# A change to a kernel

A Trainium2 kernel in Tile. Each change is traced through the code before it is run; then its result is given, and at the end why.

## The inputs

From the reference program:

~~~python
D_MODEL = 1024
BATCH = 1
SEQ = 1024
DEPTH = 1
EPS = 1e-6
CONV_WIDTH = 4
N_BRANCHES = 3
GMLP_WIDTH = D_MODEL
GMLP_GROUPS = 8
GMLP_GROUP_DIM = GMLP_WIDTH // GMLP_GROUPS
GMLP_CHUNK = 128
LRU_WIDTH = D_MODEL
LRU_HEADS = 8
LRU_HEAD_DIM = LRU_WIDTH // LRU_HEADS
LRU_C = 8.0
SSD_WIDTH = D_MODEL
SSD_HEAD_DIM = 64
SSD_HEADS = SSD_WIDTH // SSD_HEAD_DIM
SSD_GROUPS = 4
SSD_HEADS_PER_GROUP = SSD_HEADS // SSD_GROUPS
SSD_STATE = 128
SSD_CHUNK = 128
SSD_CONV_DIM = SSD_WIDTH + 2 * SSD_GROUPS * SSD_STATE
MLP_HIDDEN = 4 * D_MODEL
GMLP_IN = 2 * GMLP_WIDTH
LRU_IN = 2 * LRU_WIDTH
SSD_IN = SSD_WIDTH + SSD_CONV_DIM + SSD_HEADS
GATE_IN = N_BRANCHES * D_MODEL
D_IN = GMLP_IN + LRU_IN + SSD_IN + GATE_IN
SPLIT_POINTS = (GMLP_IN,
                GMLP_IN + LRU_IN,
                GMLP_IN + LRU_IN + SSD_WIDTH,
                GMLP_IN + LRU_IN + SSD_WIDTH + SSD_CONV_DIM,
                GMLP_IN + LRU_IN + SSD_IN)
~~~

The reference program's inputs, by name, type and shape:

~~~text
x: float32 [1, 1024, 1024]
norm_mix_g: float32 [1, 1024]
w_in: float32 [1, 1024, 10256]
b_gate: float32 [1, 3, 1024]
gmlp_ln_g: float32 [1, 1024]
gmlp_ln_b: float32 [1, 1024]
gmlp_w_s: float32 [1, 8, 128, 128]
gmlp_b_s: float32 [1, 8, 128]
lru_conv_w: float32 [1, 4, 1024]
lru_conv_b: float32 [1, 1024]
lru_w_r: float32 [1, 8, 128, 128]
lru_b_r: float32 [1, 1024]
lru_w_i: float32 [1, 8, 128, 128]
lru_b_i: float32 [1, 1024]
lru_lambda: float32 [1, 1024]
ssd_conv_w: float32 [1, 4, 2048]
ssd_conv_b: float32 [1, 2048]
ssd_dt_bias: float32 [1, 16]
ssd_a_log: float32 [1, 16]
ssd_d: float32 [1, 16]
ssd_norm_g: float32 [1, 1024]
w_branch_a: float32 [1, 1024, 1024]
w_branch_b: float32 [1, 1024, 1024]
w_branch_c: float32 [1, 1024, 1024]
w_out: float32 [1, 1024, 1024]
norm_mlp_g: float32 [1, 1024]
w_mlp_up: float32 [1, 1024, 4096]
w_mlp_down: float32 [1, 4096, 1024]
final_norm_g: float32 [1024]
~~~

## The kernel

This version passes the check below. Parts that the changes do not touch are left out, as marked.

~~~python
from contextlib import ExitStack
import concourse.bass as bass
import concourse.tile as tile
from concourse import mybir
from concourse._compat import with_exitstack
from concourse.masks import make_identity
F32 = mybir.dt.float32
F32R = mybir.dt.float32r
I32 = mybir.dt.int32
AF = mybir.ActivationFunctionType
ALU = mybir.AluOpType
ENG = mybir.EngineType
IN_ORDER = {ENG.PE, ENG.Activation}
P = 128
T = 1024
D = 1024
KD = D // P
NCH = T // P
HF = 512
EPS = 1e-6
GELU_C = 0.044715
GELU_S = 0.7978845608028654
C_U, C_V, C_XB, C_GATE, C_Z, C_XBC, C_DT, C_G = 0, 1024, 2048, 3072, 4096, 5120, 7168, 7184
VBLOCKS = ((678, 346, False), (0, 340, True), (340, 338, False))
SPACER = 32
WARM = 18
AHEAD = 2
@with_exitstack
def trunk_kernel(ctx: ExitStack, tc: tile.TileContext, x, norm_mix_g, w_in, b_gate, gmlp_ln_g, gmlp_ln_b,
# ... lines 30 to 36 left out
    base = ctx.enter_context(tc.tile_pool(name="base", bufs=1))
    wp = ctx.enter_context(tc.tile_pool(name="w", bufs=6))
    rawp = ctx.enter_context(tc.tile_pool(name="raw", bufs=2))
    small = ctx.enter_context(tc.tile_pool(name="small", bufs=1))
    auxp = ctx.enter_context(tc.tile_pool(name="auxps", bufs=4, space=bass.MemoryType.PSUM))
    wide = ExitStack()
    first = ExitStack()
    rowsp = first.enter_context(tc.tile_pool(name="rowsps", bufs=4, space=bass.MemoryType.PSUM))
    dram = ctx.enter_context(tc.tile_pool(name="scratch", bufs=1, space=bass.MemoryType.DRAM))
    normed = ExitStack()
    xp = normed.enter_context(tc.tile_pool(name="xn", bufs=16, side="right"))
    acts = ExitStack()
    pools = [acts.enter_context(tc.tile_pool(name="act", bufs=15))]
    mixers, vectors = ExitStack(), ExitStack()
    halfp = mixers.enter_context(tc.tile_pool(name="half", bufs=16))
    lrup = vectors.enter_context(tc.tile_pool(name="lruw", bufs=1))
    const = vectors.enter_context(tc.tile_pool(name="const", bufs=1))
    uid = [0]
    def nm(s):
        uid[0] += 1
        return f"{s}_{uid[0]}"
    def act(shape=(P, T), dt=F32):
        return pools[0].tile(list(shape), dt, tag="act", name=nm("a"))
    def half_(shape=(P, HF), dt=F32):
        return halfp.tile(list(shape), dt, tag="half", name=nm("h"))
    def aux():
        return auxp.tile([P, HF], F32, tag="aux", name=nm("aux"))
    def sm(n, tag, dt=F32, bufs=None):
        return small.tile([P, n], dt, tag=tag, name=nm(tag), bufs=bufs)
    sm(SPACER, "spacer")
    tt = nc.vector.tensor_tensor
    stt = nc.vector.scalar_tensor_tensor
    ts = nc.vector.tensor_scalar
    actv = nc.scalar.activation
    mm = nc.tensor.matmul
    def hsl(h):
        return slice(h * HF, h * HF + HF)
    def v_load(bi, k2, pool):
        c0, n, has_dt = VBLOCKS[bi]
        raw = pool.tile([P, 2, HF], F32, tag="raw", name=nm("raw")) if pool else act((P, 2, HF))
        rsl = slice(k2 * 256, k2 * 256 + 256)
        nc.sync.dma_start(out=raw[:, :, :n], in_=w_in[rsl, C_V + c0:C_V + c0 + n].rearrange("(k p) e -> p k e", p=P))
        if has_dt:
            nc.sync.dma_start(out=raw[:, :, n:n + 16], in_=w_in[rsl, C_DT:C_DT + 16].rearrange("(k p) e -> p k e", p=P))
        return raw
    def rsqrt_col(dst, v, scale, e):
        nh, r, q = sm(1, "rsq_v", bufs=2), sm(1, "rsq_r", bufs=2), sm(1, "rsq_q", bufs=2)
        ts(out=r, in0=v, scalar1=scale, scalar2=e, op0=ALU.mult, op1=ALU.add)
        ts(out=nh, in0=r, scalar1=-0.5, scalar2=None, op0=ALU.mult)
        ts(out=r.bitcast(I32), in0=r.bitcast(I32), scalar1=-0.5, scalar2=float(0x5F3759DF), op0=ALU.mult, op1=ALU.add)
        for i in range(3):
            stt(out=q, in0=r, scalar=nh, in1=r, op0=ALU.mult, op1=ALU.mult)
            stt(out=(dst if i == 2 else r), in0=q, scalar=1.5, in1=r, op0=ALU.add, op1=ALU.mult)
    def rsqrt_cols(dst, v, scale, e):
        n = v.shape[-1]
        nh, r, q = (sm(4, f"rsqn_{i}")[:, :n] for i in "vrq")
        ts(out=r, in0=v, scalar1=scale, scalar2=e, op0=ALU.mult, op1=ALU.add)
        ts(out=nh, in0=r, scalar1=-0.5, scalar2=None, op0=ALU.mult)
        ts(out=r.bitcast(I32), in0=r.bitcast(I32), scalar1=-0.5, scalar2=float(0x5F3759DF), op0=ALU.mult, op1=ALU.add)
        gtt, gts = nc.gpsimd.tensor_tensor, nc.gpsimd.tensor_scalar
        for i in range(3):
            gtt(out=q, in0=r, in1=r, op=ALU.mult)
            gtt(out=q, in0=q, in1=nh, op=ALU.mult)
            gts(out=q, in0=q, scalar1=1.0, scalar2=1.5, op0=ALU.mult, op1=ALU.add)
            gtt(out=(dst if i == 2 else r), in0=q, in1=r, op=ALU.mult)
    def split(dst_hi, dst_lo, src, eng=None, cast=None):
        if cast:
            cast.tensor_copy(out=dst_hi, in_=src)
        else:
            actv(dst_hi, src, AF.Copy)
        (eng or nc.vector).tensor_tensor(out=dst_lo, in0=src, in1=dst_hi.bitcast(F32), op=ALU.subtract)
    class Pairs:
        def __init__(self, *new):
            self.t, self.new = {}, new
        def tile(self, part, half, kp):
            if (part, half, kp) not in self.t:
                self.t[part, half, kp] = self.new[half % len(self.new)]((P, 2, 4, P), F32R)
            return self.t[part, half, kp]
        def rhs(self, part, k, half):
            return self.tile(part, half, k // 2)[:, k % 2]
        def tok(self, part, k, c):
            return self.tile(part, c // 4, k // 2)[:, k % 2, c % 4]
    class Whole:
        def __init__(self, hi, lo):
            self.p = (hi, lo)
        def rhs(self, part, k, half):
            return self.p[part][k][:, hsl(half)]
    def transpose_rows(row):
        ps = [rowsp.tile([P, HF], F32, tag="rps", name=nm("rps")) for _ in range(2)]
        for k in range(KD):
            nc.tensor.transpose(out=ps[k // 4][:, k % 4 * P:(k % 4 + 1) * P], in_=row[:, k * P:(k + 1) * P], identity=ident)
        return ps
    def x_high(ps, c, q):
        for k in range(4 * q, 4 * q + 4):
            actv(X.tok(0, k, c), ps[q][:, k % 4 * P:(k % 4 + 1) * P], AF.Identity, scale=g2c[:, k:k + 1])
    def x_low(ps, c, q):
        for k in range(4 * q, 4 * q + 4):
            stt(out=X.tok(1, k, c), in0=ps[q][:, k % 4 * P:(k % 4 + 1) * P], scalar=g2c[:, k:k + 1],
                in1=X.tok(0, k, c).bitcast(F32), op0=ALU.mult, op1=ALU.subtract)
    def w_pair(in_w):
        if not in_w:
            return act((P, 2, HF), F32R), act((P, 2, HF), F32R)
        return [wp.tile([P, 2, HF], F32R, tag="w", name=nm("wb")) for _ in range(2)]
# ... lines 140 to 155 left out
    X = Pairs(lambda shape, dt_: xp.tile(list(shape), dt_, tag="xn", name=nm("xn")))
    def load_rows(rws, parts):
        r = 0
        for a in parts:
            nc.sync.dma_start(out=rws[r:r + a.shape[0], :P], in_=a)
            r += a.shape[0]
    def columns(name, rws, n, pool=const):
        ps = aux()
        nc.tensor.transpose(out=ps[:, :n], in_=rws[:n, :P], identity=ident[:n, :n])
        cols = pool.tile([P, n], F32, name=name)
        nc.vector.tensor_copy(out=cols, in_=ps[:, :n])
        return cols
    def rows_of(a):
        return a.rearrange("(n p) -> n p", p=P)
# ... lines 170 to 173 left out
        stt(out=na, in0=v, scalar=-1.0, in1=v, op0=ALU.mult, op1=ALU.min)
        actv(na, na, AF.Exp)
        ts(out=z, in0=na, scalar1=2.0, scalar2=None, op0=ALU.add)
        nc.vector.reciprocal(out=z, in_=z)
        tt(out=z, in0=na, in1=z, op=ALU.mult)
        tt(out=z2, in0=z, in1=z, op=ALU.mult)
        ts(out=p, in0=z2, scalar1=2.0 / 17, scalar2=2.0 / 15, op0=ALU.mult, op1=ALU.add)
# ... lines 181 to 183 left out
        tt(out=p, in0=p, in1=z, op=ALU.mult)
        stt(out=dst, in0=v, scalar=0.0, in1=p, op0=ALU.max, op1=ALU.add)
    def gelu2(dst, ps, w):
        sq = act()[:, :w]
        actv(sq, ps, AF.Square)
        stt(out=sq, in0=sq, scalar=1.0 / GELU_C, in1=ps, op0=ALU.add, op1=ALU.mult)
        actv(sq, sq, AF.Tanh, scale=GELU_S * GELU_C)
        stt(out=dst, in0=sq, scalar=1.0, in1=ps, op0=ALU.add, op1=ALU.mult)
    dtb = const.tile([P, 16], F32, name="dtb")
    al = const.tile([P, 16], F32, name="al")
    dtr = const.tile([P, NCH, 16], F32, name="dtr")
    dcol = const.tile([P, 8], F32, name="dcol")
    bs = const.tile([P, 8, P], F32, name="bs")
    wT = const.tile([P, 8, P], F32, name="wT")
    acs = const.tile([P, P], F32, name="acs")
    nacs = const.tile([P, P], F32, name="nacs")
    v2 = [None] * NCH
    v_raw = [[None] * 4 for _ in VBLOCKS]
    def v_matmuls(bi, wk, c, ps, ks):
        c0, n, has_dt = VBLOCKS[bi]
        nt = n + (16 if has_dt else 0)
        for k in ks:
            for i, (a, w) in enumerate(((0, 0), (0, 1), (1, 0))):
                mm(ps[:, :nt], X.tok(a, k, c), wk[k][w], start=(k == 0 and i == 0), stop=(k == KD - 1 and i == 2))
    def v_chunk(bi, wk, c):
        c0, n, has_dt = VBLOCKS[bi]
        nt = n + (16 if has_dt else 0)
        ps = aux()
        v_matmuls(bi, wk, c, ps, range(KD))
        gelu2(v2[c][:, c0:c0 + n], ps[:, :n], n)
        if has_dt:
            tt(out=dtr[:, c, :], in0=ps[:, n:nt], in1=dtb, op=ALU.add)
    def v_block(bi, wk):
        for c in range(NCH):
            v_chunk(bi, wk, c)
    def gelu_in(c):
        c0, n, _ = VBLOCKS[0]
        ps, sq = v_ps[c], act()[:, :n]
        actv(sq, ps[:, :n], AF.Square)
        stt(out=sq, in0=sq, scalar=1.0 / GELU_C, in1=ps[:, :n], op0=ALU.add, op1=ALU.mult)
        return sq
    def gelu_out(c, sq):
        c0, n, _ = VBLOCKS[0]
        actv(sq, sq, AF.Tanh, scale=GELU_S * GELU_C)
        stt(out=v2[c][:, c0:c0 + n], in0=sq, scalar=1.0, in1=v_ps[c][:, :n], op0=ALU.add, op1=ALU.mult)
    with tc.manual_schedule():
        rows, v_ps, xt = [], [None] * NCH, [None] * NCH
        def row_load(c):
            rows.append(act())
            nc.sync.dma_start(out=rows[c], in_=x[c * P:(c + 1) * P, :])
# ... lines 234 to 244 left out
        ident = base.tile([P, P], F32, name="ident")
        make_identity(nc, ident)
        ones = base.tile([P, P], F32, name="ones")
        nc.vector.memset(ones, 1.0)
        tri = const.tile([P, P], F32, name="tri")
        nc.gpsimd.affine_select(out=tri, in_=ones, pattern=[[1, P]], compare_op=ALU.is_ge, fill=0.0,
                                base=0, channel_multiplier=-1)
        g2c = base.tile([P, 2 * KD], F32, name="g2c")
        eps4 = base.tile([P, 1], F32, name="eps4")
# ... lines 254 to 256 left out
        def row_sum(c):
            actv(v2[NCH - 1], rows[c], AF.Square, accum_out=ss[:, c:c + 1])
        def row_root(a, b):
            (rsqrt_cols if a else rsqrt_col)(rs[:, a:b], ss[:, a:b], 1.0 / D, EPS)
        def row_scale(c, pool=False):
            if pool:
                nc.gpsimd.tensor_scalar(out=rows[c], in0=rows[c], scalar1=rs[:, c:c + 1], scalar2=0.0, op0=ALU.mult, op1=ALU.add)
            else:
                ts(out=rows[c], in0=rows[c], scalar1=rs[:, c:c + 1], scalar2=None, op0=ALU.mult)
        def v_start(c, ks):
            if ks[0] == 0:
                v_ps[c] = aux()
            v_matmuls(0, wv0, c, v_ps[c], ks)
# ... lines 270 to 351 left out
    mainp = wide.enter_context(tc.tile_pool(name="mainps", bufs=2, space=bass.MemoryType.PSUM))
    va = columns("va", acs, P, base)
    BG, LNG, LNB, LCB, LBR, LBI, LAM, SNG, SCB, LCW = 0, 24, 32, 40, 48, 56, 64, 72, 80, 96
    vb = columns("vb", nacs, 64)
    vh = base.tile([P, P], F32, name="vh")
    ts(out=vh, in0=va, scalar1=0.5, scalar2=None, op0=ALU.mult)
    scw = const.tile([P, 64], F32, name="scw")
    ts(out=scw, in0=vb, scalar1=0.5, scalar2=None, op0=ALU.mult)
    nlam = const.tile([P, 8], F32, name="nlam")
    ts(out=nlam, in0=va[:, LAM:LAM + 8], scalar1=-1.0, scalar2=None, op0=ALU.mult)
    spl = const.tile([P, 8], F32, name="spl")
    softplus(spl, nlam)
    s1 = const.tile([P, 8], F32, name="s1")
    ts(out=s1, in0=spl, scalar1=-2.0, scalar2=None, op0=ALU.mult)
    s2 = const.tile([P, 8], F32, name="s2")
    ts(out=s2, in0=spl, scalar1=-4.0, scalar2=None, op0=ALU.mult)
    wps = [aux() for _ in range(2)]
    for i in range(8):
# ... lines 370 to 375 left out
    for q in range(2):
# ... lines 377 to 379 left out
        for i in range(4):
            g = q * 4 + i
            stt(out=bs[:, g, :], in0=ps[:, i * P:(i + 1) * P], scalar=vh[:, LNB + g:LNB + g + 1], in1=bs[:, g, :], op0=ALU.mult, op1=ALU.add)
    wv2 = v_weights(2)
    v_block(1, wv1)
    sub = ALU.subtract
    def w4(shape=(P, T), dt=F32):
        return wp.tile(list(shape), dt, tag="w", name=nm("wt"))
    def r4(shape=(P, T), dt=F32):
        return rawp.tile(list(shape), dt, tag="raw", name=nm("rt"))
    def seventh(ps, lhs, rhs, new):
        n = 0
        for kk in range(4):
            for l, r in ((0, 0), (0, 1), (1, 0)):
                mm(ps, lhs[l][kk], rhs[r][kk], start=(new and n == 0), stop=(n == 11), skip_group_check=not new)
                n += 1
    class Weights:
        def __init__(self, src, col, new):
            self.new = new
            self.a, self.b = r4((P, KD, P)), act((P, KD, P))
            for t, c0 in ((self.a, col), (self.b, col + P)):
                nc.sync.dma_start(out=t, in_=src[:, c0:c0 + P].rearrange("(k p) e -> p k e", p=P))
            self.op = {}
        def both(self, names, t):
            hi, lo = self.new((P, KD, P), F32R), self.new((P, KD, P), F32R)
            split(hi, lo, t)
            for i, n in enumerate(names):
                self.op[n] = [[p[:, 4 * i + kk, :] for kk in range(4)] for p in (hi, lo)]
        def cast1(self):
            self.both(("A11", "A12"), self.a)
        def sums1(self):
            self.s12, self.s34 = act((P, KD, P)), act((P, KD, P))
            tt(out=self.s12[:, 0:4], in0=self.b[:, 0:4], in1=self.b[:, 4:8], op=ALU.add)
            tt(out=self.s34[:, 0:4], in0=self.a[:, 0:4], in1=self.b[:, 0:4], op=sub)
        def sums2(self):
            tt(out=self.s12[:, 4:8], in0=self.s12[:, 0:4], in1=self.a[:, 0:4], op=sub)
            tt(out=self.s34[:, 4:8], in0=self.a[:, 4:8], in1=self.s12[:, 4:8], op=sub)
        def cast12(self):
            self.both(("S1", "S2"), self.s12)
        def cast34(self):
            self.both(("S3", "S4"), self.s34)
        def cast22(self):
            t = act((P, KD, P), F32R)
            split(t[:, 0:4], t[:, 4:8], self.b[:, 4:8])
            self.op["A22"] = [[t[:, 4 * p + kk, :] for kk in range(4)] for p in range(2)]
    def wtile(src):
        raw = rawp.tile([P, KD, P], F32, tag="raw", name=nm("raw"))
        nc.sync.dma_start(out=raw, in_=src.rearrange("(k p) e -> p k e", p=P))
        hi = wp.tile([P, KD, P], F32R, tag="w", name=nm("wh"))
        lo = wp.tile([P, KD, P], F32R, tag="w", name=nm("wl"))
        actv(hi, raw, AF.Copy)
        actv(lo, hi.bitcast(F32), AF.Copy, scale=-1.0)
        nc.gpsimd.dma_start(out=lo, in_=raw, accum_op=ALU.add)
        return hi, lo
    queue, ready, pending = [], [], []
    def unit(src, a, post):
        queue.append((src, a, post))
    def later(gen):
        pending.append(gen)
    def step():
        for g_ in list(pending):
            try:
                next(g_)
            except StopIteration:
                pending.remove(g_)
    def ahead(n):
        while len(ready) < min(n, len(queue)):
            ready.append(wtile(queue[len(ready)][0]))
    def product(ps, w, a, halves=(0, 1)):
        n = 0
        for k in range(KD):
            for wi, ai in ((0, 0), (0, 1), (1, 0)):
                for h in halves:
                    mm(ps[:, hsl(h)], w[wi][:, k, :], a.rhs(ai, k, h), start=(n == 0), stop=(n == 3 * KD - 1))
                n += 1
    def one_unit():
        ahead(AHEAD + 1)
        src, a, post = queue.pop(0)
        w = ready.pop(0)
        ps = mainp.tile([P, T], F32, tag="ps", name=nm("ps"))
        product(ps, w, a)
        post(ps)
        step()
    def run():
        while queue:
            one_unit()
    def unit_in(col, post):
        unit(w_in[:, col:col + P], X, post)
    def conv(dst, ps, taps, bias):
        actv(dst, ps, AF.Identity, scale=taps[3], bias=bias)
        for j in (1, 2, 3):
            stt(out=dst[:, j:], in0=ps[:, :T - j], scalar=taps[3 - j], in1=dst[:, j:], op0=ALU.mult, op1=ALU.add)
    yd = {b: dram.tile([KD, P, T], F32, name=f"y{b}_d") for b in "abc"}
    gd = [dram.tile([KD, P, T], F32, name=f"g{b}_d") for b in range(3)]
    yr_d = dram.tile([KD, P, T], F32, name="yr_d")
    hr_d = dram.tile([KD, P, T], F32, name="hr_d")
    dt = const.tile([P, NCH, 16], F32, name="dt")
    na = const.tile([P, 16], F32, name="na")
    adt = const.tile([P, NCH, 16], F32, name="adt")
    etot = const.tile([P, P], F32, name="etot")
    w2 = const.tile([P, NCH, 16], F32, name="w2")
    acs_d = dram.tile([2, P, P], F32, name="acs_d")
    acs_v = acs_d.rearrange("t (c h) l -> t c h l", h=16)
    def dt_stages():
        softplus(dt.rearrange("p c h -> p (c h)"), dtr.rearrange("p c h -> p (c h)"))
        tc.keep_in_program_order(actv(na, al, AF.Exp))
        ts(out=adt, in0=dt, scalar1=-1.0, scalar2=None, op0=ALU.mult)
        tt(out=adt, in0=adt, in1=na.unsqueeze(1).to_broadcast([P, NCH, 16]), op=ALU.mult)
        yield
        adt_f = adt.rearrange("p c h -> p (c h)")
        ps_a = aux()
        mm(ps_a[:, :P], tri, adt_f, start=True, stop=True)
        mm(ps_a[:, P:2 * P], ones, adt_f, start=True, stop=True)
        nc.vector.tensor_copy(out=acs, in_=ps_a[:, :P])
        actv(etot, ps_a[:, P:2 * P], AF.Exp)
        w2f = w2.rearrange("p c h -> p (c h)")
        tt(out=w2f, in0=ps_a[:, P:2 * P], in1=acs, op=ALU.subtract)
        actv(w2f, w2f, AF.Exp)
        tt(out=w2f, in0=w2f, in1=dt.rearrange("p c h -> p (c h)"), op=ALU.mult)
        yield
        ps_t = aux()
        nc.tensor.transpose(out=ps_t[:, :P], in_=acs, identity=ident)
        acsT = act((P, 2, P))
        nc.vector.tensor_copy(out=acsT[:, 0, :], in_=ps_t[:, :P])
        actv(acsT[:, 1, :], ps_t[:, :P], AF.Exp)
        nc.gpsimd.dma_start(out=acs_d.rearrange("t r l -> r t l"), in_=acsT)
        yield
    decays = dt_stages()
    next(decays)
    later(decays)
    def ssd_units(g):
        S = {}
        def xbc(key, ct):
            def post(ps):
                c = act()
                conv(c, ps, [scw[:, j * 16 + ct:j * 16 + ct + 1] for j in range(4)], vh[:, SCB + ct:SCB + ct + 1])
                t = act()
                actv(t, c, AF.Tanh)
                stt(out=c, in0=t, scalar=1.0, in1=c, op0=ALU.add, op1=ALU.mult)
                S[key] = c
                if key == "x1":
                    later(ssd_stages(g, S))
            unit_in(C_XBC + ct * P, post)
        xbc("b", 8 + g)
        xbc("c", 12 + g)
        xbc("x0", 2 * g)
        xbc("x1", 2 * g + 1)
    def ssd_stages(g, S):
# ... lines 528 to 531 left out
        def tok(c):
            return slice(c * P, (c + 1) * P)
        def rows_in(half):
            for q in (2 * half, 2 * half + 1):
                e = E[q] = act((P, 2, 4, P))
                for cc in range(2):
                    nc.gpsimd.dma_start(out=e[:, cc], in_=acs_v[0, 2 * q + cc, hs, :].partition_broadcast(P))
        def s1_(half):
# ... lines 540 to 563 left out
            for q in (2 * half, 2 * half + 1):
                e = E[q]
                for cc in range(2):
                    for h in range(4):
                        col = (2 * q + cc) * 16 + 4 * g + h
                        actv(e[:, cc, h, :], e[:, cc, h, :], AF.Relu, scale=-1.0, bias=acs[:, col:col + 1])
                actv(e, e, AF.Exp, scale=-1.0)
                for cc in range(2):
                    i = (2 * q + cc) % 4
                    tt(out=e[:, cc], in0=e[:, cc], in1=cbm[:, i].unsqueeze(1).to_broadcast([P, 4, P]), op=ALU.mult)
        def s2_(half):
            for q in (2 * half, 2 * half + 1):
# ... lines 576 to 581 left out
                for cc in range(2):
# ... lines 583 to 588 left out
                    for h in range(4):
                        col = c * 16 + 4 * g + h
                        o = slice(h * 64, h * 64 + 64)
                        stt(out=dst[:, o], in0=pv[q][:, cc, o], scalar=etot[:, col:col + 1],
                            in1=st[:, cc * 256 + h * 64:cc * 256 + h * 64 + 64], op0=ALU.mult, op1=ALU.add)
        def s3_(half):
            tk = hsl(half)
            for j in range(2):
# ... lines 597 to 606 left out
                tt(out=y, in0=yi, in1=y, op=ALU.add)
                stt(out=y, in0=Xf[j][:, tk], scalar=dcol[:, 2 * g + j:2 * g + j + 1], in1=y, op0=ALU.mult, op1=ALU.add)
                nc.gpsimd.dma_start(out=yr_d[2 * g + j][:, tk], in_=y)
        rows_in(0)
        yield
        s1_(0)
        yield
        s2_(0)
        yield
        s3_(0)
        rows_in(1)
        yield
        s1_(1)
        yield
        s2_(1)
        yield
        s3_(1)
    PLAIN = 6
    def lru_units(h):
        S = {}
        def post_x(ps):
            xb = S["xb"] = act()
            conv(xb, ps, [va[:, LCW + j * 8 + h:LCW + j * 8 + h + 1] for j in range(4)], va[:, LCB + h:LCB + h + 1])
            wraw = lrup.tile([P, 256], F32, tag="lr", name=nm("lr"))
            tc.keep_in_program_order(nc.sync.dma_start(out=wraw[:, :P], in_=lru_w_r[0, h]))
            tc.keep_in_program_order(nc.sync.dma_start(out=wraw[:, P:], in_=lru_w_i[0, h]))
            S["w"] = [lrup.tile([P, 256], F32R, tag=f"lw{i}", name=nm("lw")) for i in range(2)]
            split(S["w"][0], S["w"][1], wraw)
            S["xs"] = []
            for half in range(2):
                p_ = half_(dt=F32R), half_(dt=F32R)
                split(p_[0], p_[1], xb[:, hsl(half)])
                S["xs"].append(p_)
            if h < PLAIN:
                later(stages(False))
            elif h == 7:
                v_group(0)
        def post_g(ps):
            S["g2"] = act()
            gelu2(S["g2"], ps, T)
            later(stages(True))
        def stages(gated):
            if not gated:
                yield
            xb, w = S["xb"], S["w"]
            y = act()
            for half in range(2):
                tk = hsl(half)
                tri_ = []
                for q in range(2):
                    ps = aux()
                    for n, (wi, ai) in enumerate(((0, 0), (0, 1), (1, 0))):
                        mm(ps, w[wi][:, q * P:(q + 1) * P], S["xs"][half][ai], start=(n == 0), stop=(n == 2))
                    t = half_()
                    o = (LBR, LBI)[q] + h
                    actv(t, ps, AF.Tanh, scale=0.5, bias=vh[:, o:o + 1])
                    tri_.append(t)
                tr, ti = tri_
                m = half_()
                actv(m, tr, AF.Exp, scale=s2[:, h:h + 1], bias=s2[:, h:h + 1])
                actv(tr, tr, AF.Tanh, scale=s1[:, h:h + 1], bias=s1[:, h:h + 1])
                stt(out=m, in0=m, scalar=1.0, in1=tr, op0=ALU.add, op1=ALU.mult)
                stt(out=tr, in0=m, scalar=2.0, in1=m, op0=ALU.add, op1=ALU.mult)
                nc.gpsimd.tensor_scalar(out=m, in0=m, scalar1=1.0, scalar2=1.0, op0=ALU.mult, op1=ALU.add)
                actv(tr, tr, AF.Sqrt, scale=-1.0 / 16)
                stt(out=ti, in0=ti, scalar=1.0, in1=xb[:, tk], op0=ALU.add, op1=ALU.mult)
                nc.gpsimd.tensor_tensor(out=ti, in0=ti, in1=tr, op=ALU.mult)
                nc.vector.tensor_tensor_scan(out=y[:, tk], data0=m, data1=ti, initial=(0.0 if half == 0 else y[:, HF - 1:HF]),
                                             op0=ALU.mult, op1=ALU.add)
            if gated:
                nc.gpsimd.tensor_tensor(out=S["g2"], in0=y, in1=S["g2"], op=ALU.mult)
                nc.gpsimd.dma_start(out=yd["b"][h], in_=S["g2"])
            else:
                nc.gpsimd.dma_start(out=hr_d[h], in_=y)
        unit_in(C_XB + h * P, post_x)
        if h >= PLAIN:
            unit_in(C_GATE + h * P, post_g)
    v_of = {}
    def v_group(g):
        if g < 8:
            v_of[g] = act((P, NCH, P))
            nc.gpsimd.dma_start(out=v_of[g], in_=vn_d[:, g * P:(g + 1) * P].rearrange("(c p) d -> p c d", p=P))
    def gmlp_unit(g):
        def stages(u2):
            if g == 0:
                later(x_forms())
            elif g == 5:
                later(first_pair())
            yield
            vg = v_of.pop(g)
            y = act()
            for half in range(2):
                ps = aux()
                for i in range(4):
                    mm(ps[:, i * P:(i + 1) * P], vg[:, half * 4 + i, :], wT[:, g, :], start=True, stop=True)
                stt(out=y[:, hsl(half)].rearrange("p (c t) -> p c t", t=P), in0=ps.rearrange("p (c t) -> p c t", t=P),
                    scalar=vh[:, LNG + g:LNG + g + 1], in1=bs[:, g, :].unsqueeze(1).to_broadcast([P, 4, P]), op0=ALU.mult, op1=ALU.add)
            nc.gpsimd.tensor_tensor(out=y, in0=y, in1=u2, op=ALU.mult)
            nc.gpsimd.dma_start(out=yd["a"][g], in_=y)
        def post(ps):
            u2 = act()
            gelu2(u2, ps, T)
            later(stages(u2))
            v_group(g + 1)
        unit_in(C_U + g * P, post)
    XF = {n: [[X.rhs(part, 4 * kh + kk, th) for kk in range(4)] for part in range(2)]
          for n, kh, th in (("B11", 0, 0), ("B21", 1, 0), ("B22", 1, 1), ("T3", 0, 1))}
    def x_forms():
# ... lines 715 to 717 left out
        for kp in range(2):
            def quarter(part, kh, th):
                return X.tile(part, th, 2 * kh + kp).bitcast(F32)
            def in_halves(name, t):
                for kk in range(2):
                    pr = half_((P, 4, P), F32R), half_((P, 4, P), F32R)
                    for part in range(2):
                        XF[name][part][2 * kp + kk] = pr[part]
                    split(pr[0], pr[1], t[:, kk])
# ... lines 727 to 730 left out
            tt(out=t3, in0=t3, in1=e, op=ALU.add)
            yield
            tt(out=d, in0=quarter(0, 0, 0), in1=t3, op=ALU.add)
            tt(out=d, in0=quarter(1, 0, 0), in1=d, op=ALU.add)
            in_halves("T2", d)
            yield
            tt(out=e, in0=quarter(0, 1, 1), in1=d, op=sub)
            tt(out=e, in0=quarter(1, 1, 1), in1=e, op=ALU.add)
            in_halves("T1", e)
            yield
            tt(out=d, in0=quarter(0, 1, 0), in1=d, op=sub)
            tt(out=d, in0=quarter(1, 1, 0), in1=d, op=ALU.add)
            pr = act((P, 2, 4, P), F32R), act((P, 2, 4, P), F32R)
            split(pr[0], pr[1], d)
            for part in range(2):
                for kk in range(2):
                    XF["T4"][part][2 * kp + kk] = pr[part][:, kk]
            yield
        assert not queue
        for kp in range(2):
            split(X.tile(0, 1, kp), X.tile(1, 1, kp), third[kp])
    actx_pool = []
    two = (P, 2, HF)
    def actx():
        return actx_pool[0].tile(list(two), F32, tag="actx", name=nm("x"))
    class Pair:
        def __init__(self, kind, br, e):
            self.kind, self.br, self.e, self.o, self.y = kind, br, e, {}, {}
            self.w = Weights(w_in, {"t": C_G + br * D, "z": C_Z, "g": C_GATE}[kind] + e * P, w4)
        def mul(self, ps, left, right, new):
            seventh(ps, self.w.op[left], XF[right], new)
        def gate(self, half, b, src=None):
            o = self.o[half][:, b]
            if self.kind == "t":
                col = BG + self.br * 8 + self.e + b
                actv(o, o if src is None else src, AF.Tanh, scale=0.5, bias=vh[:, col:col + 1])
            elif src is not None:
                actv(o, src, AF.Copy)
        def part(self, d, half):
            return d[self.e:self.e + 2, :, hsl(half)].rearrange("e p t -> p e t")
        def rows(self, half):
            if self.kind != "t":
                self.y[half] = actx()
                nc.sync.dma_start(out=self.y[half], in_=self.part({"z": yr_d, "g": hr_d}[self.kind], half))
        def done(self, half):
            if self.kind == "t":
                nc.gpsimd.dma_start(out=self.part(gd[self.br], half), in_=self.o[half])
            else:
                later({"z": self.post_z, "g": self.post_g}[self.kind](half))
        def post_g(self, half):
            o, y, t = self.o[half], self.y[half], actx()
            actv(t, o, AF.Square)
            stt(out=t, in0=t, scalar=1.0 / GELU_C, in1=o, op0=ALU.add, op1=ALU.mult)
            actv(t, t, AF.Tanh, scale=GELU_S * GELU_C)
            yield
            stt(out=o, in0=t, scalar=1.0, in1=o, op0=ALU.add, op1=ALU.mult)
            tt(out=o, in0=o, in1=y, op=ALU.mult)
            nc.gpsimd.dma_start(out=self.part(yd["b"], half), in_=o)
        def post_z(self, half):
            o, y, t = self.o[half], self.y[half], actx()
            actv(t, o, AF.Tanh, scale=0.5)
            stt(out=o, in0=t, scalar=1.0, in1=o, op0=ALU.add, op1=ALU.mult)
            tt(out=o, in0=o, in1=y, op=ALU.mult)
            actv(t, o, AF.Square)
            yield
            tt(out=t[:, 0], in0=t[:, 0], in1=t[:, 1], op=ALU.add)
            yield
            yield
            vs = aux()
            mm(vs, ones, t[:, 0], start=True, stop=True)
            r, q = y[:, 0], y[:, 1]
            actv(r, vs, AF.Sqrt, scale=1.0 / 256, bias=eps4)
            nc.vector.reciprocal(out=r, in_=r)
            tt(out=q, in0=r, in1=r, op=ALU.mult)
            stt(out=q, in0=vs, scalar=256 * 4.0 * EPS, in1=q, op0=ALU.add, op1=ALU.mult)
            ts(out=q, in0=q, scalar1=-0.5 / 256, scalar2=1.5, op0=ALU.mult, op1=ALU.add)
            tt(out=r, in0=r, in1=q, op=ALU.mult)
            for b in range(2):
                col = SNG + self.e + b
                stt(out=o[:, b], in0=o[:, b], scalar=va[:, col:col + 1], in1=r, op0=ALU.mult, op1=ALU.mult)
            nc.gpsimd.dma_start(out=self.part(yd["c"], half), in_=o)
        def p1(self):
            self.b1 = gps.tile([P, HF], F32, tag="gps", name=nm("gps"))
            self.mul(self.b1, "A11", "B11", True)
            self.o[0] = act(two)
            actv(self.o[0][:, 0], self.b1, AF.Copy)
        def p2(self):
            b0 = gps.tile([P, HF], F32, tag="gps", name=nm("gps"))
            self.mul(b0, "A12", "B21", True)
            tt(out=self.o[0][:, 0], in0=b0, in1=self.o[0][:, 0], op=ALU.add)
        def p5(self):
            self.b2 = aux()
            self.mul(self.b2, "S1", "T1", True)
            self.o[1] = act(two)
            actv(self.o[1][:, 1], self.b2, AF.Copy)
            self.gate(0, 0)
            self.rows(1)
        def p6(self):
            self.mul(self.b1, "S2", "T2", False)
            actv(self.o[1][:, 0], self.b1, AF.Copy)
        def p3(self):
            self.mul(self.b2, "S4", "B22", False)
            tt(out=self.o[1][:, 0], in0=self.b2, in1=self.o[1][:, 0], op=ALU.add)
        def p7(self):
            self.mul(self.b1, "S3", "T3", False)
            tt(out=self.o[1][:, 1], in0=self.b1, in1=self.o[1][:, 1], op=ALU.add)
            for b in range(2):
                self.gate(1, b)
            self.done(1)
            self.rows(0)
        def p4(self):
            self.mul(self.b1, "A22", "T4", False)
            self.gate(0, 1, self.b1)
            self.done(0)
    pairs = [(br, e) for br in (2, 1, 0) for e in range(0, KD, 2)]
    pairs = [("t",) + p_ for p_ in pairs]
    for i in range(3):
        pairs.insert(5 * i + 1, ("z", 0, 2 * i))
        pairs.insert(5 * i + 3, ("g", 0, 2 * i))
    pairs.insert(15, ("z", 0, 6))
    cur = []
    def first_pair():
        z = Pair(*pairs.pop(0))
        cur.append(z)
        yield
        z.w.cast1()
        z.w.sums1()
        z.w.sums2()
        yield
        z.w.cast12()
    for r, heads in enumerate(((0, 1), (2, 3), (4,), (5, 6, 7))):
        ssd_units(r)
        for h in heads:
            lru_units(h)
    for g in range(8):
        gmlp_unit(g)
    ahead(AHEAD)
    v_block(2, wv2)
    vn_d = dram.tile([T, D], F32, name="vn_d")
    for c in range(NCH):
        st = sm(12, "bst")
        for i in range(2):
            nc.vector.bn_stats(out=st[:, 6 * i:6 * i + 6], in_=v2[c][:, hsl(i)])
        mv = sm(2, "bmv")
        nc.vector.bn_aggr(out=mv, in_=st.rearrange("p (a b) -> p a b", b=6))
        rs = sm(1, "lrs")
        rsqrt_col(rs, mv[:, 1:2], 1.0, 4.0 * EPS)
        ts(out=v2[c], in0=v2[c], scalar1=mv[:, 0:1], scalar2=rs, op0=ALU.subtract, op1=ALU.mult)
        nc.gpsimd.dma_start(out=vn_d[c * P:(c + 1) * P, :], in_=v2[c])
    run()
    while pending:
        step()
    wide.close()
    gatep = ExitStack()
    gps = gatep.enter_context(tc.tile_pool(name="gateps", bufs=4, space=bass.MemoryType.PSUM, reuse_waits="tile"))
    late, more = [], []
    def act3(shape=(P, T), dt=F32):
        return late[0].tile(list(shape), dt, tag="act3", name=nm("b"))
    def act1(shape=(P, T), dt=F32):
        return more[0].tile(list(shape), dt, tag="act1", name=nm("c"))
    BRANCHES = (("c", 2, w_branch_c), ("b", 1, w_branch_b), ("a", 0, w_branch_a))
    ORDER = (("A12", "B21"), ("A11", "B11"), ("S1", "T1"), ("S4", "B22"), ("S2", "T2"), ("S3", "T3"), ("A22", "T4"))
    NM = len(BRANCHES) * len(ORDER)
    L, R, OP, gate_in, merged, prior, mps, defer = {}, {}, {}, {}, {}, {}, {}, {}
    last = []
    M = Pairs(act3)
    def w_view(b, name, h):
        eh, kh = int(name[1]) - 1, int(name[2]) - 1
        r0 = kh * HF + 256 * h
        return BRANCHES[b][2][0][r0:r0 + 256, hsl(eh)].rearrange("(k p) e -> p k e", p=P)
    def y_view(b, name, h):
        kh, th = int(name[1]) - 1, int(name[2]) - 1
        return yd[BRANCHES[b][0]][4 * kh + 2 * h:4 * kh + 2 * h + 2, :, hsl(th)].rearrange("k p t -> p k t")
    def w_load(b, name, new, key=None):
        L[b, key or name] = [new(two) for _ in range(2)]
        for h, t in enumerate(L[b, key or name]):
            nc.sync.dma_start(out=t, in_=w_view(b, name, h))
    def y_load(b, name):
        R[b, name] = [act1(two) for _ in range(2)]
        for h, t in enumerate(R[b, name]):
            nc.sync.dma_start(out=t, in_=y_view(b, name, h))
    def y_first(b, new):
        R[b, "first"] = [new(two, F32R) for _ in range(2)]
        for h, t in enumerate(R[b, "first"]):
            nc.sync.dma_start(out=t.bitcast(F32), in_=y_view(b, "B21", h))
    def gate_load(b, eh, th):
        for j in range(2):
            t = gate_in[b, eh, th, j] = act(two)
            e = 4 * eh + 2 * j
            nc.scalar.dma_start(out=t, in_=gd[BRANCHES[b][1]][e:e + 2, :, hsl(th)].rearrange("e p t -> p e t"))
    def add_into(out_, in_):
        nc.gpsimd.dma_start(out=out_, in_=in_, accum_op=ALU.add)
    def sums_load(b):
        w_load(b, "A21", w4, "S")
        for h in range(2):
            add_into(L[b, "S"][h], w_view(b, "A22", h))
    def op_new(b, i, side):
        if b == 0 and i == 0:
            return act
        if i == 0:
            return act3 if side == 0 else act1
        if b == 2:
            return {(2, 1): act, (4, 1): act, (5, 1): act1, (6, 0): act, (6, 1): act1}.get((i, side), act3)
        return act3
    def make(b, i, s):
# ... lines 936 to 938 left out
        if side == 0:
# ... lines 940 to 942 left out
            if i == 2:
                actv(src, src, AF.Copy, scale=-1.0)
                add_into(src, L[b, "A11"][h])
                for k in range(2 * h):
# ... lines 947 to 993 left out
    def to_operand(q, j, t):
        eh, th = q
        tv = t.rearrange("p k (c l) -> p k c l", c=4)
        h_, l_ = M.tile(0, th, 2 * eh + j), M.tile(1, th, 2 * eh + j)
        actv(h_, tv, AF.Copy, scale=0.5)
        stt(out=l_, in0=tv, scalar=0.5, in1=h_.bitcast(F32), op0=ALU.mult, op1=ALU.subtract)
    def finish(b, r, q, j, t):
        if b == 0:
# ... lines 1002 to 1018 left out
    def collect(b, r, p, ps):
# ... lines 1020 to 1025 left out
        q, of = {1: ((0, 0), 0), 4: ((0, 1), 3), 5: ((1, 1), 2), 6: ((1, 0), None)}[r]
        g = gate_in[b, q[0], q[1], j]
        if of is None:
            stt(out=g[:, s], in0=g[:, s], scalar=1.0, in1=ps, op0=ALU.add, op1=ALU.mult)
        else:
            t = prior[b, of, j]
            tt(out=t[:, s], in0=ps, in1=t[:, s], op=ALU.add)
            if s == 1:
                stt(out=g, in0=g, scalar=1.0, in1=t, op0=ALU.add, op1=ALU.mult)
        if s == 1:
            finish(b, r, q, j, g)
# ... lines 1037 to 1050 left out
        if b == 2 and r == 6 and p < 3:
            wo_make(0, p)
        d = defer.pop((n, p), None)
        if d:
            d()
        collect(b, r, p, ps)
    wo, wo_raw = [[], []], {}
    def wo_load(nb, k2):
        t = wo_raw[nb, k2] = r4(two)
        nc.sync.dma_start(out=t, in_=w_out[k2 * 256:k2 * 256 + 256, hsl(nb)].rearrange("(k p) e -> p k e", p=P))
    def wo_make(nb, k2):
        hi, lo = w_pair(nb == 0 and k2 < 3)
        split(hi, lo, wo_raw.pop((nb, k2)))
        wo[nb] += [(hi[:, k, :], lo[:, k, :]) for k in range(2)]
        if nb * 4 + k2 + 2 < 8:
            wo_load(*divmod(nb * 4 + k2 + 2, 4))
    vectors.close()
    gx = ExitStack()
    actx_pool.append(gx.enter_context(tc.tile_pool(name="actx", bufs=4, reuse_waits="tile")))
    z, prev = cur.pop(), None
    with tc.manual_schedule():
        z.w.cast22()
        while z:
            nxt = Pair(*pairs.pop(0)) if pairs else None
            z.p1()
            z.w.cast34()
            step()
            if prev:
                prev.p4()
                step()
            z.p2()
            if nxt:
                nxt.w.cast1()
            else:
                w_load(0, "A12", r4)
                y_first(0, act)
                w_load(0, "A11", w4)
            step()
            z.p5()
            if nxt:
                nxt.w.sums1()
            else:
                make(0, 0, 2)
            step()
            z.p6()
            if nxt:
                nxt.w.sums2()
                nxt.w.cast12()
            else:
                sums_load(0)
                make(0, 0, 3)
            step()
            z.p3()
            if nxt:
                nxt.w.cast22()
            else:
                make(0, 0, 0)
            step()
            z.p7()
            if not nxt:
                make(0, 0, 1)
            step()
            prev, z = z, nxt
    assert not pending
# ... lines 1115 to 1119 left out
    more.append(mixers.enter_context(tc.tile_pool(name="act1", bufs=12, reuse_waits="tile")))
    normed.close()
    late.append(ctx.enter_context(tc.tile_pool(name="act3", bufs=16, side="right", reuse_waits="tile")))
# ... lines 1123 to 1129 left out
    aux2p = ctx.enter_context(tc.tile_pool(name="aux2ps", bufs=4, space=bass.MemoryType.PSUM, reuse_waits="tile"))
    def aux2():
        return aux2p.tile([P, HF], F32, tag="aux2", name=nm("aux2"))
# ... lines 1133 to 1142 left out
    pools[0] = ctx.enter_context(tc.tile_pool(name="act2", bufs=27, reuse_waits="tile"))
    skipped = [act() for _ in range(25)]
    H = []
    def residual(c):
        h = act()
        nc.scalar.dma_start(out=h, in_=x[c * P:(c + 1) * P, :])
        H.append(h)
# ... lines 1150 to 1152 left out
    NF = w_up.shape[1] // P
    NS = NF // 2
    h_d = dram.tile([NCH, P, D], F32, name="h_d")
    FORMS = ("A11", "A12", "A22", "S1", "S2", "S3", "S4")
    u_d = dram.tile([len(FORMS), NS, P, HF], F32, name="u_d")
    def out_products(ps, nb, c, ks):
        for k in ks:
            for a, w in ((0, 0), (0, 1), (1, 0)):
                mm(ps, M.tok(a, k, c), wo[nb][k][w], start=(k == 0 and a + w == 0), stop=(k == KD - 1 and a == 1))
# ... lines 1162 to 1182 left out
    def row_rms(row, junk):
        ssum = sm(1, "ssum", bufs=2)
        actv(junk, row, AF.Square, accum_out=ssum)
        rs = sm(1, "rs", bufs=2)
        rsqrt_col(rs, ssum, 1.0 / D, EPS)
        return rs
    def norm_scale(row):
        xn = act()
        rs = row_rms(row, xn)
        actv(xn, row, AF.Identity, scale=rs)
        return xn
    def transpose_plain(xn, c):
        th = c // 4
        for q in range(2):
            ps = aux()
            for i in range(4):
                k = q * 4 + i
                nc.tensor.transpose(out=ps[:, i * P:(i + 1) * P], in_=xn[:, k * P:(k + 1) * P], identity=ident)
            for i in range(4):
                k = q * 4 + i
                if (th, k // 2) not in Nf:
                    Nf[th, k // 2] = act((P, 2, HF))
                actv(Nf[th, k // 2][:, k % 2, (c % 4) * P:(c % 4 + 1) * P], ps[:, i * P:(i + 1) * P], AF.Identity, scale=g2c[:, KD + k:KD + k + 1])
    forms = {}
    def form(name, ts_, new):
        pr = []
        for t in ts_:
            hi, lo = new((P, 2, HF), F32R), new((P, 2, HF), F32R)
            split(hi, lo, t)
            pr.append((hi, lo))
        forms[name] = [[pr[kk // 2][part][:, kk % 2, :] for kk in range(4)] for part in range(2)]
    def quad(th, kh):
        return [Nf[th, 2 * kh], Nf[th, 2 * kh + 1]]
    def square_relu(c):
        actv(c, c, AF.Relu)
        actv(c, c, AF.Square)
    class Super:
        def __init__(self, s, w):
            self.s, self.w = s, w
        def mul(self, ps, left, right, new):
            seventh(ps, self.w.op[left], forms[right], new)
        def store(self, names, t):
            i = FORMS.index(names[0])
            if len(names) == 1:
                nc.gpsimd.dma_start(out=u_d[i, self.s], in_=t)
            else:
                nc.gpsimd.dma_start(out=u_d[i:i + 2, self.s].rearrange("f p t -> p f t"), in_=t.rearrange("p (f t) -> p f t", f=2))
        def p1(self):
            self.b1 = aux2()
            self.mul(self.b1, "A11", "B11", True)
            self.o0 = act()
            actv(self.o0[:, hsl(0)], self.b1, AF.Copy)
        def p2(self, square=True):
            b0 = aux()
            self.mul(b0, "A12", "B21", True)
            c = self.o0[:, hsl(0)]
            tt(out=c, in0=b0, in1=c, op=ALU.add)
            if square:
                self.square_first()
        def square_first(self):
            c = self.o0[:, hsl(0)]
            square_relu(c)
            self.store(("A11",), c)
        def p5(self):
            self.b2 = aux()
            self.mul(self.b2, "S1", "T1", True)
            self.o1 = act()
            actv(self.o1[:, hsl(1)], self.b2, AF.Copy)
        def p6(self):
            self.mul(self.b1, "S2", "T2", False)
            actv(self.o0[:, hsl(1)], self.b1, AF.Copy)
        def p3(self):
            self.mul(self.b2, "S4", "B22", False)
            c = self.o0[:, hsl(1)]
            tt(out=c, in0=self.b2, in1=c, op=ALU.add)
            square_relu(c)
        def p7(self):
            self.mul(self.b1, "S3", "T3", False)
            c = self.o1[:, hsl(1)]
            tt(out=c, in0=self.b1, in1=c, op=ALU.add)
            square_relu(c)
        def sums(self):
            self.s12, self.s34 = act(), act()
            a11, a21, a22 = self.o0[:, hsl(0)], self.o0[:, hsl(1)], self.o1[:, hsl(1)]
            tt(out=self.s34[:, hsl(0)], in0=a11, in1=a21, op=sub)
            tt(out=self.s12[:, hsl(0)], in0=a21, in1=a22, op=ALU.add)
            tt(out=self.s12[:, hsl(1)], in0=self.s12[:, hsl(0)], in1=a11, op=sub)
            self.store(("S1", "S2"), self.s12)
        def p4(self):
            self.mul(self.b1, "A22", "T4", False)
            c = self.o1[:, hsl(0)]
            actv(c, self.b1, AF.Relu)
            actv(c, c, AF.Square)
        def last_sum(self):
            tt(out=self.s34[:, hsl(1)], in0=self.o1[:, hsl(0)], in1=self.s12[:, hsl(1)], op=sub)
            self.store(("A12", "A22"), self.o1)
            self.store(("S3", "S4"), self.s34)
    NJ = NF // KD
    BURSTS = (("S1", "T1"), ("S4", "B22"), ("A12", "B21"), ("A11", "B11"), ("S2", "T2"), ("S3", "T3"), ("A22", "T4"))
    NB = NJ * len(BURSTS)
    W2, U2, OPS = {}, {}, {}
    def dn_weights(j, name, new):
        if j == NJ:
            return
        kh, nb = int(name[1]) - 1, int(name[2]) - 1
        src = w_dn[j * D:(j + 1) * D, hsl(nb)].rearrange("(k h p) e -> h p k e", h=2, p=P)[kh]
        W2[j, name] = [new((P, 2, HF)) for _ in range(2)]
        for i, t in enumerate(W2[j, name]):
            nc.sync.dma_start(out=t, in_=src[:, 2 * i:2 * i + 2])
    def dn_rows(n, new):
        if n >= NB:
            return
        j, i = divmod(n, 7)
        f = FORMS.index(BURSTS[i][0])
        U2[n] = [new((P, 2, HF)) for _ in range(2)]
        for h, t in enumerate(U2[n]):
            nc.sync.dma_start(out=t, in_=u_d[f, 4 * j + 2 * h:4 * j + 2 * h + 2].rearrange("s p t -> p s t"))
    def dn_prepare(n):
        j, i = divmod(n, 7)
        left, right = BURSTS[i]
        B = lambda name: W2[j, name]
# ... lines 1304 to 1309 left out
        for h in range(2):
# ... lines 1311 to 1319 left out
            elif right == "B11":
                tt(out=B("B12")[h], in0=B("B22")[h], in1=B("B12")[h], op=sub)
            yield
        if right == "B11":
            dn_weights(j + 1, "B22", r4)
# ... lines 1325 to 1329 left out
        for h in range(2):
# ... lines 1331 to 1333 left out
            if h == 1:
                OPS[n] = [[[pr[kk // 2][part][:, kk % 2, :] for kk in range(4)] for part in range(2)] for pr in (u, w)]
                dn_rows(n + 2, w4)
            yield
    def dn_steps():
        for n in range(NB):
            yield from dn_prepare(n)
    main = {}
    def dn_product(n, p):
# ... lines 1343 to 1356 left out
        tt(out=h, in0=ps, in1=h, op=ALU.add)
        return c, nb
    def advance(gen):
        next(gen, None)
    def plain_weights():
        pr = []
        for b in range(2):
            t = r4((P, KD, P))
            nc.sync.dma_start(out=t, in_=w_up[:, b * P:(b + 1) * P].rearrange("(k p) e -> p k e", p=P))
            hi, lo = w4((P, KD, P), F32R), w4((P, KD, P), F32R)
            pr.append((t, hi, lo))
        return pr
    def plain(z, b, half, w):
        ps = (aux2 if half == 0 else aux)()
        n = 0
        for k in range(KD):
            f = forms[f"B{k // 4 + 1}{half + 1}"]
            for l, r in ((0, 0), (0, 1), (1, 0)):
                mm(ps, w[1 + l][:, k, :], f[r][k % 4], start=(n == 0), stop=(n == 3 * KD - 1))
                n += 1
        o = (z.o0, z.o1)[b][:, hsl(half)]
        actv(o, ps, AF.Relu)
        return o
    with tc.manual_schedule():
# ... lines 1381 to 1419 left out
        for j in range(2):
            tt(out=T1[j], in0=n12[j], in1=n11[j], op=sub)
        z1.p2(False)
        form("T1", T1, act3)
        for j in range(2):
# ... lines 1425 to 1454 left out
        for s in range(2, NS):
# ... lines 1456 to 1467 left out
            if last:
                advance(dn)
            z.p2()
            if nxt:
                nxt.cast1()
# ... lines 1473 to 1502 left out
        H = [None] * NCH
# ... lines 1504 to 1512 left out
        def out_row(c, nb, o):
            nc.sync.dma_start(out=out[c * P:(c + 1) * P, hsl(nb)], in_=o)
        def row_scale(c):
            rs = roots[:, c:c + 1]
            tt(out=sums[c, 0], in0=sums[c, 0], in1=sums[c, 1], op=ALU.add)
            rsqrt_col(rs, sums[c, 0], 1.0 / D, EPS)
            return rs
        def last_rows(c, rs, left):
            o = scaled[c]
            left(o[:, hsl(0)], rs)
            out_row(c, 0, o[:, hsl(0)])
            actv(o[:, hsl(1)], o[:, hsl(1)], AF.Identity, scale=rs)
            out_row(c, 1, o[:, hsl(1)])
        def by_scalar(o, rs):
            actv(o, o, AF.Identity, scale=rs)
        def by_vector(o, rs):
            ts(out=o, in0=o, scalar1=rs, scalar2=None, op0=ALU.mult)
        waiting = None
# ... lines 1531 to 1562 left out
_INS = ['x', 'norm_mix_g', 'w_in', 'b_gate', 'gmlp_ln_g', 'gmlp_ln_b', 'gmlp_w_s', 'gmlp_b_s', 'lru_conv_w',
# ... lines 1564 to 1566 left out
_OUTS = [((1, 1024, 1024), 'float32')]
def kernel(**inputs):
# ... lines 1569 to 1575 left out
    for name in _INS:
        a = _np.ascontiguousarray(inputs[name])
        arrays[f"in_{name}_dram"] = a
        args.append(nc.dram_tensor(f"in_{name}_dram", a.shape, _mybir.dt.from_np(a.dtype), kind="ExternalInput").ap())
    for i, (shape, dtype) in enumerate(_OUTS):
        dt = _mybir.dt.from_np(_np.dtype(dtype))
        args.append(nc.dram_tensor(f"out_{i}_dram", shape, dt, kind="ExternalOutput").ap())
# ... lines 1583 to 1587 left out
~~~

## The check

Each version is built for the chip and then run in the instruction-level simulator with its race detector on. The run must end, and the outputs must be finite and agree with the reference within bounds. A version can fail by a data race, a semaphore race, a deadlock, NaN or inf, wrong values, a read of memory that it has not written, or a refusal by the build. The simulator fills memory that was never written with NaN and refuses most reads of bytes that still belong to an earlier tile. Tile gives a tile its slot at its first write; tiles of one tag take their slots in the order in which the code first writes them, while other ready work may be reordered; a deadlock over slots is found when the kernel is built. The race detector takes semaphore waits and drains, with what follows from them, as order. Queue order serves between TensorE's matmuls and transposes, except in the row-tile case below; on another engine it does not order a compute instruction's write after an earlier compute instruction's read, whatever the distance. It also counts as data races, when nothing orders them, two engines on one PSUM bank and 32-partition quadrant, reads included; two matmuls from different row tiles of one tiling mode into one bank and quadrant; and two Pool instructions in which different Q7 cores both read or both write the same 16 partitions, the cores being counted from each operand's start partition. A wait on an engine's compute instruction covers its earlier compute instructions. Most reads of SBUF or PSUM bytes last written under another tensor's name are refused, padding included.

## Change 1, to the kernel above

~~~diff
--- before.py
+++ after.py
@@ -784,12 +784,17 @@
             actv(t, t, AF.Tanh, scale=GELU_S * GELU_C)
             yield
             stt(out=o, in0=t, scalar=1.0, in1=o, op0=ALU.add, op1=ALU.mult)
+            yield
             tt(out=o, in0=o, in1=y, op=ALU.mult)
             nc.gpsimd.dma_start(out=self.part(yd["b"], half), in_=o)
         def post_z(self, half):
             o, y, t = self.o[half], self.y[half], actx()
+            if half == 0:
+                for _ in range(3):
+                    yield
             actv(t, o, AF.Tanh, scale=0.5)
             stt(out=o, in0=t, scalar=1.0, in1=o, op0=ALU.add, op1=ALU.mult)
+            yield
             tt(out=o, in0=o, in1=y, op=ALU.mult)
             actv(t, o, AF.Square)
             yield
@@ -800,11 +805,15 @@
             mm(vs, ones, t[:, 0], start=True, stop=True)
             r, q = y[:, 0], y[:, 1]
             actv(r, vs, AF.Sqrt, scale=1.0 / 256, bias=eps4)
+            yield
             nc.vector.reciprocal(out=r, in_=r)
+            yield
             tt(out=q, in0=r, in1=r, op=ALU.mult)
             stt(out=q, in0=vs, scalar=256 * 4.0 * EPS, in1=q, op0=ALU.add, op1=ALU.mult)
+            yield
             ts(out=q, in0=q, scalar1=-0.5 / 256, scalar2=1.5, op0=ALU.mult, op1=ALU.add)
             tt(out=r, in0=r, in1=q, op=ALU.mult)
+            yield
             for b in range(2):
                 col = SNG + self.e + b
                 stt(out=o[:, b], in0=o[:, b], scalar=va[:, col:col + 1], in1=r, op0=ALU.mult, op1=ALU.mult)
@@ -858,7 +867,7 @@
         z.w.sums2()
         yield
         z.w.cast12()
-    for r, heads in enumerate(((0, 1), (2, 3), (4,), (5, 6, 7))):
+    for r, heads in enumerate(((0, 1), (2, 3), (4, 5), (6, 7))):
         ssd_units(r)
         for h in heads:
             lru_units(h)
@@ -1075,10 +1084,10 @@
             z.p1()
             z.w.cast34()
             step()
+            z.p2()
             if prev:
+                step()
                 prev.p4()
-                step()
-            z.p2()
             if nxt:
                 nxt.w.cast1()
             else:
~~~

### Trace

1. The hunks.
- `post_g`: one more `yield` before the multiply by `y`; `o` ("act"), `y` and `t` ("actx", bufs=4) live one step longer.
- `post_z`: three yields at the start for half 0, five more in the body; touches "actx" `y`, `t`, "act" `o`, and "aux" `vs` (PSUM, bufs=4).
- Head grouping: `lru_units(5)` moves before `ssd_units(3)`; touches "act", "half", "aux".
- Pair loop: `z.p2()` moves before `prev.p4()`; touches "gps" (PSUM, bufs=4) and the step at which `done(0)` registers a generator.

2. Pair order. Nine "t" pairs plus inserts at 1, 3, 6, 8, 11, 13, 15 give t z t g t t z t g t t z t g t z: 16 pairs, 12 before the last insert is counted from 15 entries, so the "t" count is 3×4 = 12, not nine. Corrected: indices 0 t, 1 z, 2 t, 3 g, 4 t, 5 t, 6 z, 7 t, 8 g, 9 t, 10 t, 11 z, 12 t, 13 g, 14 t, 15 z, 16 to 18 t; 19 pairs.

3. Steps per trip. With `prev`: S1 after `p1`, S2 after `p2`, then `prev.p4()`, S3, `p5`, S4, `p6`, S5, `p3`, S6, `p7`, S7. Seven steps, as before.

4. `post_z(1)` of a z pair in trip n is registered in `p7`. It has 3 + 5 = 8 yields, so nine segments.
- n.S7: tanh, first write of `t1`.
- (n+1).S1: multiply by `y1`, Square. S2: add. S3: empty.
- S4: `vs = aux()`, matmul, Sqrt. S5: reciprocal. S6: last read of `vs`. S7: Newton step.
- (n+2).S1: final `stt`, last read of `y1`, store.

5. `post_z(0)` is registered by `prev.p4()` in trip n+1, between S2 and S3, and has 11 yields.
- (n+1).S3 to S5: empty. S6: first write of `t0`. S7: multiply.
- (n+2).S1: add. S2: empty. S3: matmul, last read of `t0`. S5: last read of `vs`.
- (n+2).S7: last read of `y0`.

6. Does "actx" run out? For z in trip n and g in trip n+2, first writes come in this order: `y1z` (n.p5), `y0z` (n.p7, `rows(0)`), `t1z` (n.S7), `t0z` ((n+1).S6), `y1g` ((n+2).p5), `y0g` ((n+2).p7), `t1g` ((n+2).S7).
- At `t0z`: `y1z` and `y0z` are live, and `t1z` was last read at (n+1).S4. At most four slots.
- At `y1g`: `y1z` ended at (n+2).S1 and `t0z` at (n+2).S3; only `y0z` is live.
- At `y0g` and `t1g`: `y0z`, `y1g`, `y0g`, `t1g` make four, the pool's size.
- `t0g` is written at (n+3).S3; `y0z` ended at (n+2).S7, and `post_g(1)` ends at (n+3).S2.
Every new tile finds a slot whose readers are earlier in program order.

7. The tight spacing g (13) then z (15). `post_g(0)` runs at 14.S3, S4 and S5, finishing before `y1z` at 15.p5. For g (3) and z (6) the gap is wider.

8. Does `assert not pending` hold? The last z is trip 15; `post_z(0)` ends at 17.S7, and trip 18 still follows. It holds with seven steps spare.

9. "aux". Each pair's `b2` lives from `p5` to `p3`. Writes in order: `b2`(n+1), `vs1` at S4, `vs0` at (n+2).S3, `b2`(n+2). At most two are live of four. `vs` is its own tile with `start=True`, so it does not clear the bits that `p3` accumulates on.

10. "gps". Before `prev.p4()` the live tiles are `prev.b1`, `z.b1` and `b0`: three of four. In trip n+1, `b1`(n+1) needs a slot while `b1`(n) is live; `b0`(n) and `b1`(n−1) were finished in trip n. Even under strict rotation, b1(n−1), b0(n−1), b1(n), b0(n), b1(n+1) reuses the slot of `b1`(n−1), released by `p4` in trip n. `b0` has its own bank, so `p4`'s `new=False` accumulation is untouched.

11. "act" (bufs=15) and "w". A z pair's `o[1]` now lives to (n+2).S1 and `o[0]` to (n+2).S7, about one trip longer. Peak near trip n+2: `o` of z (2 until S1, then 1), of n+1 (2), of n+2 (2), `a22` tiles (up to 3), `b`, `s12`, `s34` of two pairs (up to 5): about 13 of 15. The `y_first(0, act)` loads fall in trip 18, after z has ended. `prev.p4()` still precedes `nxt.w.cast1()`, and it reads only the "act" tile A22, so "w" is unchanged.

12. Head regrouping. `lru_units(5)` is plain (`h < PLAIN`), one unit, and writes `hr_d[5]`. `ssd_units(3)` now has three lru units and the gmlp units behind it, instead of four lru units. Its stages take seven steps from unit "x1": they end at gmlp unit 2, overlapping `x_forms` (registered at gmlp unit 0) by about one more step. The allocations of `s1_`, `s2_`, `s3_` and `x_forms` are partly left out, so that peak of "act" and "half" cannot be summed.

13. Forecast. The printed lifetimes fit "actx", "aux", "gps" and "act", the pending assertion holds, and Tile tracks the data dependencies. The riskiest new access is the write of `t1g` with four "actx" tiles live; `bufs=4` holds exactly that, and the final `stt` of `post_z(0)` in the same step frees `y0z`. The remaining risk is a slot deadlock from step 12. The version is expected to pass.

Verdict before the run: it passes the check (chance of passing: 70 in 100).

### Result

The version passed the check. It also gave the right result on a Trainium2 chip.

## Why change 1 passed

A near version deadlocked:

~~~text
DeadlockException: Deadlock detected!
Tile x_880_6002 (needed by I-6003, InstActivation from kernel.py::782) is waiting for a slot of tag 'actx' of pool 'actx' (bufs=4); all of that tag's slots are held by x_841_5709, x_852_5771, x_872_5935, x_879_5997.
If the tiles on a line above must be live at the same time, raise bufs= for their tag or give some of them another tag.
  line 1592, in kernel: with _tile.TileContext(nc) as tc:
~~~

From that version to this one:

~~~diff
--- before.py
+++ after.py
@@ -791,5 +791,5 @@
             o, y, t = self.o[half], self.y[half], actx()
             if half == 0:
-                for _ in range(4):
+                for _ in range(3):
                     yield
             actv(t, o, AF.Tanh, scale=0.5)
@@ -804,14 +804,14 @@
             vs = aux()
             mm(vs, ones, t[:, 0], start=True, stop=True)
-            yield
-            r, nh, q = y[:, 0], y[:, 1], t[:, 1]
-            ts(out=r, in0=vs, scalar1=1.0 / 256, scalar2=4.0 * EPS, op0=ALU.mult, op1=ALU.add)
-            ts(out=nh, in0=r, scalar1=-0.5, scalar2=None, op0=ALU.mult)
-            ts(out=r.bitcast(I32), in0=r.bitcast(I32), scalar1=-0.5, scalar2=float(0x5F3759DF), op0=ALU.mult, op1=ALU.add)
-            for _ in range(3):
-                yield
-                tt(out=q, in0=r, in1=r, op=ALU.mult)
-                tt(out=q, in0=q, in1=nh, op=ALU.mult)
-                stt(out=r, in0=q, scalar=1.5, in1=r, op0=ALU.add, op1=ALU.mult)
+            r, q = y[:, 0], y[:, 1]
+            actv(r, vs, AF.Sqrt, scale=1.0 / 256, bias=eps4)
+            yield
+            nc.vector.reciprocal(out=r, in_=r)
+            yield
+            tt(out=q, in0=r, in1=r, op=ALU.mult)
+            stt(out=q, in0=vs, scalar=256 * 4.0 * EPS, in1=q, op0=ALU.add, op1=ALU.mult)
+            yield
+            ts(out=q, in0=q, scalar1=-0.5 / 256, scalar2=1.5, op0=ALU.mult, op1=ALU.add)
+            tt(out=r, in0=r, in1=q, op=ALU.mult)
             yield
             for b in range(2):
~~~

The rule comes from the code and the message: tag "actx" has `bufs=4`, and a tile's first write needs a slot whose readers do not depend on that write.

The tight place is a "z" pair in trip n followed by a "g" pair in trip n+2. At the seventh `step()` of that trip, `post_g(1)` writes `t` with `actv(t, o, AF.Square)`, while the g pair holds `y[1]` and `y[0]`.

Here `range(3)` plus eight yields gives `post_z(0)` twelve segments. Its `t` is last read by `mm(vs, ones, t[:, 0], ...)` at the third step. Its `y` ends at the seventh step, just ahead of the Square.

The near version had `range(4)`, nine body yields, and `q = t[:, 1]`. There `post_z(0)` read `t` until the first step of trip n+3 and `y` until the second. The Square was then a fifth tile. By the counter in `nm`, whose gaps from 841 to 880 match the printed tile calls, the message's holders are z's half-0 `y` and `t` (x_841_5709, x_852_5771) and g's two `y` (x_872_5935, x_879_5997), with x_880_6002 as g's `t`. The Vector reads that free z's tiles are written after `post_g`'s `stt` on the waiting tile, which likely closes the cycle under `tc.manual_schedule()`. The build gave no program.

By count, either hunk alone frees a slot; not run.

The trace in hindsight. Steps 5 and 6 decided it; their "actx" counts hold.

False steps:
- Step 1, `t` lives "one step longer": its last read precedes the new `yield`.
- Step 2, "Nine", "16 pairs": twelve and 19, corrected there.
- Step 11, "reads only the "act" tile A22": `p4` also reads `XF["T4"]`, four "act" tiles missing from "about 13 of 15". That sum was a guess, and its terms were too high: in program order at most two `a22` tiles and three of `b`, `s12`, `s34` are live, not three and five.
- Step 12, "three lru units ... instead of four": four instead of five, since heads 6 and 7 queue two each.
- Step 12, "end at gmlp unit 2": unit 1 by the printed yields.

Step 12 rested on left-out lines. The pass settles the "act" and "half" slot doubts of steps 11 and 12.

To carry over. When yields are added to a deferred generator, or it reuses a tile as late scratch, place each tile's first write and last read on the loop's `step()` calls. Count the live tiles of the tag against `bufs` where the next generator first writes its own tile.
